# A change to a kernel

A Trainium2 kernel in Tile. Each change is traced through the code before it is run; then its result is given, and at the end why.

## The inputs

From the reference program:

~~~python
D_MODEL = 2048
BATCH = 1
SEQ = 256
DEPTH = 1
H_A = 8
KV_A = 2
HPG_A = H_A // KV_A
HD_A = 128
L_CMP = 32
STRIDE_CMP = 16
L_SEL = 64
N_SEL = 8
WIN_A = 512
H_B = 8
KV_B = 2
HPG_B = H_B // KV_B
HD_B = 64
WIN_B = 128
H_C = 4
HD_C = 128
BLK_C = 256
TOPK_C = 3
Q_BLOCK = 128
GATHER_CHUNK = 64
N_GROUPS = 4
EXP_PER_GROUP = 8
N_EXPERTS = N_GROUPS * EXP_PER_GROUP
D_EXPERT = 256
TOPK_EXPERT = 2
LN_EPS = 1e-5
NEG_INF = -1e30
Q_A_W = H_A * HD_A
KV_A_W = 3 * 2 * KV_A * HD_A
GATE_A_W = 3 * H_A
Q_B_W = H_B * HD_B
KV_B_W = KV_B * HD_B
C_W = H_C * HD_C
MERGE_W = 3 * D_MODEL
IN_WIDTHS = (Q_A_W, KV_A_W, GATE_A_W, Q_B_W, KV_B_W, KV_B_W, C_W, C_W, C_W, MERGE_W)
D_IN = sum(IN_WIDTHS)
kernel_name = 'hybrid_nsa_swa_moba_hmoe'
~~~

The reference program's inputs, by name, type and shape:

~~~text
x: float32 [1, 256, 2048]
w_in: float32 [1, 2048, 11032]
nsa_cmp_pos: float32 [1, 2, 32, 128]
nsa_cmp_w: float32 [1, 2, 32, 128, 128]
sink_b: float32 [1, 8]
w_br_a: float32 [1, 1024, 2048]
w_br_b: float32 [1, 512, 2048]
w_br_c: float32 [1, 512, 2048]
w_out: float32 [1, 2048, 2048]
ln1_g: float32 [1, 2048]
ln1_b: float32 [1, 2048]
w_group: float32 [1, 2048, 4]
b_group: float32 [1, 4]
w_router: float32 [1, 2048, 32]
b_router: float32 [1, 32]
w_gate: float32 [1, 32, 2048, 256]
w_up: float32 [1, 32, 2048, 256]
w_down: float32 [1, 32, 256, 2048]
ln2_g: float32 [1, 2048]
ln2_b: float32 [1, 2048]
~~~

## The kernel

This version passes the check below. Parts that the changes do not touch are left out, as marked.

~~~python
import math
from contextlib import ExitStack
import concourse.bass as bass
import concourse.tile as tile
from concourse import mybir
from concourse.masks import make_identity
from concourse._compat import with_exitstack
F32 = mybir.dt.float32
F32R = mybir.dt.float32r
I32 = mybir.dt.int32
AF = mybir.ActivationFunctionType
ALU = mybir.AluOpType
AX = mybir.AxisListType
PSUM = bass.MemoryType.PSUM
P = 128
T = 256
NB = 2
D = 2048
KD = D // P
# ... lines 20 to 24 left out
ALPHA = 2.0 ** 0.25
NE = 32
DE = 256
CAP = 64
MAX_EXT = 7
NRING0 = 1
NRING = 10
V_SLC, V_WIN, V_B, V_C, V_G = 0, 256, 512, 640, 1152
@with_exitstack
def hybrid_layer(ctx, tc, ins, out, taps=None):
    nc = tc.nc
    ve, sc, pe, gp = nc.vector, nc.scalar, nc.tensor, nc.gpsimd
    def tap(name, ap):
        if taps and name in taps:
            nc.sync.dma_start(out=taps[name], in_=ap)
# ... lines 40 to 42 left out
    def const(shape, nm, dt=F32):
        return cst.tile([P, *shape], dt, name=nm)
    def iota(nm, shape, pattern, base, mult):
        t = const(shape, nm)
        gp.iota(t, pattern=pattern, base=base, channel_multiplier=mult, allow_small_or_imprecise_dtypes=True)
        return t
    ring0 = ctx.enter_context(tc.tile_pool(name="ring0", bufs=1, side="left"))
    phase_a = ExitStack()
    w_pool = phase_a.enter_context(tc.tile_pool(name="wst", bufs=2, side="right", reuse_waits="tile"))
    o_pool = phase_a.enter_context(tc.tile_pool(name="oT", bufs=1, side="right", reuse_waits="tile"))
    psa_stack = ExitStack()
    psa = psa_stack.enter_context(tc.tile_pool(name="psa", bufs=1, space=PSUM, reuse_waits="tile"))
    psb_stack = ExitStack()
    psb = psb_stack.enter_context(tc.tile_pool(name="psb", bufs=1, space=PSUM, reuse_waits="tile"))
    xg_stack = ExitStack()
    xg = xg_stack.enter_context(tc.tile_pool(name="xg", bufs=1, side="left", reuse_waits="tile"))
    z_stack = ExitStack()
    zp = z_stack.enter_context(tc.tile_pool(name="zp", bufs=1, side="right", reuse_waits="tile"))
    def psum_mm(name):
        return psa.tile([P, 512], F32, tag="mm", bufs=4, name=name)
    def split(hi, lo, src):
        sc.copy(out=hi, in_=src)
        ve.tensor_tensor(out=lo, in0=src, in1=hi.bitcast(F32), op=ALU.subtract)
# ... lines 66 to 89 left out
    gp.iota(dist, pattern=[[-P, 2], [-1, P]], base=P, channel_multiplier=1, allow_small_or_imprecise_dtypes=True)
    mask = zp.tile([P, 2, P], F32, name="mask")
    gp.memset(mask, 0.0)
    gp.affine_select(out=mask[:, 0, :], in_=mask[:, 0, :], pattern=[[1, P]], compare_op=ALU.is_gt,
                     fill=-BIG, base=0, channel_multiplier=-1)
    gp.affine_select(out=mask[:, 1, :], in_=mask[:, 1, :], pattern=[[-1, P]], compare_op=ALU.is_ge,
                     fill=-BIG, base=0, channel_multiplier=1)
# ... lines 97 to 99 left out
    gp.iota(distc, pattern=[[P, 2], [-16, 15]], base=-31, channel_multiplier=1, allow_small_or_imprecise_dtypes=True)
    ve.tensor_scalar(out=okc, in0=distc, scalar1=0.0, scalar2=None, op0=ALU.is_ge)
    ve.tensor_scalar(out=maskc, in0=okc, scalar1=1.0, scalar2=BIG, op0=ALU.subtract, op1=ALU.mult)
# ... lines 103 to 106 left out
    for par in range(2):
        gp.affine_select(out=sel_k, in_=sel_k, pattern=[[-1, 30]], compare_op=ALU.not_equal, fill=1.0,
                         base=-32 * par, channel_multiplier=1)
# ... lines 110 to 115 left out
    def project(dst, scale=1.0):
# ... lines 117 to 119 left out
        ps = psum_mm(f"psz{i}")
        for k in range(KD):
            for j, (a, c) in enumerate(((wh, xh), (wh, xl), (wl, xh))):
                pe.matmul(ps[:, :T], a[:, k, :], c[:, k, :], start=(k == 0 and j == 0),
                          stop=(k == KD - 1 and j == 2))
        sc.activation(out=dst, in_=ps[:, :T], func=AF.Copy, scale=scale)
    def zt(nm, nblk, tag=None, bufs=1):
# ... lines 127 to 129 left out
    gp.memset(cin_all[:, :, :, 30:32], 0.0)
    for kv in range(2):
# ... lines 132 to 135 left out
        for g in range(2):
            win = t[:, g, :].rearrange("p (n l) -> p l n", l=16)
            for h in range(2):
                ve.tensor_tensor(
                    out=src[:, 16 * h:16 * h + 16, 15 * g:15 * g + 15], in0=win[:, :, h:h + 15],
                    in1=pos_sb[:, kv, 16 * h:16 * h + 16].unsqueeze(2).to_broadcast([P, 16, 15]), op=ALU.add)
        cin.append(src)
    psc = psb.tile([P, 512], F32, tag="o", bufs=1, name="pscmp")
    def cmp_chunk(c):
        raw = load_chunk(ins["cmpw"][c], [2, 8, P], f"cw{c}")
        for l2 in range(4):
            for kv in range(2):
                for par in range(2):
                    q = 32 * (2 * kv + par)
                    l = 8 * c + 2 * l2 + par
                    pe.matmul(psc[q:q + 32, 0:P], cin[kv][:, l, :], raw[:, kv, 2 * l2 + par, :],
# ... lines 152 to 157 left out
    ve.tensor_copy(out=csum, in_=psc[:, 0:P])
# ... lines 159 to 164 left out
    ve.tensor_copy(out=kcmp.rearrange("p g n -> p (g n)"), in_=psk[:, 0:30])
    ve.tensor_copy(out=vcmp.rearrange("p g d -> p (g d)"), in_=psk[:, P:3 * P])
    vs = zp.tile([P, NB, NVT * NV], F32, tag="vs", name="vs")
    def project_tok(evac, src, ncol, name, ah=xh, al=xl, k0=0, nk=KD):
        pss = [psum_mm(f"ps{name}_{tb}") for tb in range(NB)]
        for c in range(nk // 4):
            wh, wl = split_chunk(src[c], 4, ncol, f"{name}_{c}")
            for tb in range(NB):
                t = slice(tb * P, tb * P + P)
                for k4 in range(4):
                    k = k0 + 4 * c + k4
                    for j, (a, b) in enumerate(((ah, wh), (ah, wl), (al, wh))):
                        pe.matmul(pss[tb][:, :ncol], a[:, k, t], b[:, k4, :], start=(k == k0 and j == 0),
                                  stop=(k == k0 + nk - 1 and j == 2))
        for tb in range(NB):
            evac(tb, pss[tb])
    for n in range(NVT):
        project_tok(lambda tb, p_: sc.copy(out=vs[:, tb, n * NV:(n + 1) * NV], in_=p_[:, :NV]), ins["wv"][n], NV, f"v{n}")
    ge = zp.tile([P, NB, 8, 3], F32, name="ge")
    glog = vs[:, :, V_G:V_G + 24].rearrange("p b (h c) -> p b h c", c=3)
    sc.activation(out=ge, in_=glog, func=AF.Exp, scale=-1.0)
    ve.tensor_scalar(out=ge, in0=ge, scalar1=1.0, scalar2=None, op0=ALU.add)
# ... lines 187 to 191 left out
    def attn_probs(name, q, k, bias, bias0, sink=None, gate=None):
        ps = psb.tile([P, 512], F32, tag="s", bufs=2, name=f"ps_{name}")
        pe.matmul(ps[:, 0:P], q[:, 0:P], k[:, 0:P], start=True, stop=True)
        pe.matmul(ps[:, P:3 * P], q[:, P:2 * P], k[:, 0:2 * P], start=True, stop=True)
# ... lines 196 to 198 left out
        ve.tensor_tensor_reduce(out=s[:, 0:P], in0=ps[:, 0:P], in1=bias0, scale=1.0, scalar=init,
                                op0=ALU.add, op1=ALU.max, accum_out=st[:, 0:1])
        ve.tensor_tensor_reduce(out=s[:, P:3 * P], in0=ps[:, P:3 * P], in1=bias, scale=1.0, scalar=init,
                                op0=ALU.add, op1=ALU.max, accum_out=st[:, 1:2])
        ve.tensor_scalar(out=st[:, 2:4], in0=st[:, 0:2], scalar1=-1.0, scalar2=None, op0=ALU.mult)
        sc.activation(out=s[:, 0:P], in_=s[:, 0:P], func=AF.Exp, bias=st[:, 2:3], accum_out=st[:, 4:5])
        last_exp[0] = sc.activation(out=s[:, P:3 * P], in_=s[:, P:3 * P], func=AF.Exp, bias=st[:, 3:4],
                                    accum_out=st[:, 5:6])
        if sink is not None:
            last_exp[0] = sc.activation(out=st[:, 6:8], in_=st[:, 2:4], func=AF.Exp, bias=sink)
            ve.tensor_tensor(out=st[:, 4:6], in0=st[:, 4:6], in1=st[:, 6:8], op=ALU.add)
        if gate is not None:
            ve.tensor_tensor(out=st[:, 4:6], in0=st[:, 4:6], in1=gate, op=ALU.mult)
        ve.reciprocal(out=st[:, 4:6], in_=st[:, 4:6])
        ve.tensor_scalar(out=s[:, 0:P], in0=s[:, 0:P], scalar1=st[:, 4:5], scalar2=None, op0=ALU.mult)
        ve.tensor_scalar(out=s[:, P:3 * P], in0=s[:, P:3 * P], scalar1=st[:, 5:6], scalar2=None, op0=ALU.mult)
# ... lines 215 to 218 left out
        sc.copy(out=pT, in_=pt[:, 0:3 * P])
# ... lines 220 to 223 left out
    def evac_o(po, p0, p1, chunk):
        sc.copy(out=oh_[p0:p1, chunk, :], in_=po[p0:p1, :T])
        ve.tensor_tensor(out=ol_[p0:p1, chunk, :], in0=po[p0:p1, :T],
                         in1=oh_[p0:p1, chunk, :].bitcast(F32), op=ALU.subtract)
    def cmp_probs(i, q):
        g = i // 4
        ps = psb.tile([P, 512], F32, tag="s", bufs=2, name=f"psc{i}")
        pv = ps[:, 0:30].rearrange("p (b n) -> p b n", b=2)
        for tb in range(NB):
# ... lines 233 to 235 left out
        ve.scalar_tensor_tensor(out=s, in0=distc, scalar=-(2.0 ** -(i + 1)), in1=pv, op0=ALU.mult, op1=ALU.add)
        ve.tensor_tensor(out=s, in0=s, in1=maskc, op=ALU.add)
        ve.tensor_reduce(out=mx, in_=s, axis=AX.X, op=ALU.max)
        ve.tensor_tensor(out=s, in0=s, in1=mx.unsqueeze(2).to_broadcast([P, 2, 15]), op=ALU.subtract)
        last_exp[0] = sc.activation(out=s, in_=s, func=AF.Exp)
        ve.tensor_reduce(out=mx, in_=s, axis=AX.X, op=ALU.add)
        ve.tensor_tensor(out=mx, in0=mx, in1=ge[:, :, i, 0], op=ALU.mult)
        ve.reciprocal(out=mx, in_=mx)
        ve.tensor_tensor(out=s, in0=s, in1=okc, op=ALU.mult)
        ve.tensor_tensor(out=s, in0=s, in1=mx.unsqueeze(2).to_broadcast([P, 2, 15]), op=ALU.mult)
        pt = psb.tile([P, 512], F32, tag="t", bufs=1, name=f"ptc{i}")
        for tb in range(NB):
            pe.transpose(pt[0:15, tb * P:(tb + 1) * P], s[:, tb, :], ident)
        cT = zp.tile([P, T], F32, tag="cT", bufs=2, name=f"cT{i}")
        sc.copy(out=cT[0:15, :], in_=pt[0:15, 0:T])
        return cT
    qb = []
    for i in range(8):
# ... lines 254 to 256 left out
        if i < 4:
            if i % 2 == 0:
                qb2 = zt(f"qb{i}", 2, "q2", 2)
            qb.append(qb2[:, i % 2])
# ... lines 261 to 267 left out
        bias = zp.tile([P, 2, P], F32, tag="bias", bufs=2, name=f"bias{i}")
        ve.scalar_tensor_tensor(out=bias[:, 1, :], in0=dist[:, 1, :], scalar=-slope, in1=mask[:, 1, :],
                                op0=ALU.mult, op1=ALU.add)
        ve.tensor_scalar(out=bias[:, 0, :], in0=dist[:, 0, :], scalar1=-slope, scalar2=None, op0=ALU.mult)
        biasw = zp.tile([P, 2, P], F32, tag="biasw", bufs=2, name=f"biasw{i}")
        ve.scalar_tensor_tensor(out=biasw, in0=dist, scalar=-slope, in1=mask, op0=ALU.mult, op1=ALU.add)
        bf = bias.rearrange("p a b -> p (a b)")
        bwf = biasw.rearrange("p a b -> p (a b)")
        b0 = bias[:, 1, :]
# ... lines 277 to 279 left out
        for br, (kt, vo) in enumerate(((kslc, V_SLC), (kwin, V_WIN))):
            pT = attn_probs(f"a{br}_{i}", qa[:, 0], kt[:, g], bf, b0, gate=ge[:, :, i, br + 1])
            c0 = vo + g * P
            attn_out(po, pT, vs[:, 0, c0:c0 + P], vs[:, 1, c0:c0 + P], False, br == 1)
# ... lines 284 to 287 left out
        c0 = V_B + 64 * g
        attn_out(po[h0:h0 + 64], pT, vs[:, 0, c0:c0 + 64], vs[:, 1, c0:c0 + 64], True, True)
        evac_o(po, h0, h0 + 64, 8 + r4)
        if i % 2 == 1:
# ... lines 292 to 294 left out
            c0 = V_C + c * P
            attn_out(po, pT, vs[:, 0, c0:c0 + P], vs[:, 1, c0:c0 + P], True, True)
            evac_o(po, 0, P, 12 + c)
    z_stack.close()
    psb_stack.close()
    wrg = const([KD, 36], "wrg")
    rbias = const([36], "rbias")
    g1T, b1T = const([KD], "g1T"), const([KD], "b1T")
    ones = const([P], "ones")
    gp.memset(ones, 1.0)
    nc.sync.dma_start(out=wrg, in_=ins["wr"])
    nc.sync.dma_start(out=rbias, in_=ins["br"].partition_broadcast(P))
    nc.sync.dma_start(out=g1T, in_=ins["ln1_gT"])
    nc.sync.dma_start(out=b1T, in_=ins["ln1_bT"])
    psc_stack = ExitStack()
    psc = psc_stack.enter_context(tc.tile_pool(name="psc", bufs=1, space=PSUM, reuse_waits="tile"))
    mp = phase_a.enter_context(tc.tile_pool(name="mp", bufs=1, side="right", reuse_waits="tile"))
    mh = mp.tile([P, KD, T], F32R, name="mTh")
    ml = mp.tile([P, KD, T], F32R, name="mTl")
    gm = {}
    def gate_tile(n, b):
        i = 3 * n + b
        t = xg.tile([P, NB, 512], F32, tag="gm", bufs=6, name=f"gm{i}")
        project_tok(lambda tb, p_: sc.copy(out=t[:, tb, :], in_=p_), ins["wg"][i], 512, f"g{i}")
# ... lines 319 to 322 left out
    rtmp = mp.tile([P, KD, 36], F32, name="rtmp")
    rsum = mp.tile([P, 2, 36], F32, name="rsum")
    ve.tensor_tensor(out=rtmp, in0=wrg, in1=b1T.unsqueeze(2).to_broadcast([P, KD, 36]), op=ALU.mult)
    ve.tensor_reduce(out=rsum[:, 0, :], in_=rtmp.rearrange("p k c -> p c k"), axis=AX.X, op=ALU.add)
    ve.tensor_tensor(out=wrg, in0=wrg, in1=g1T.unsqueeze(2).to_broadcast([P, KD, 36]), op=ALU.mult)
    ve.tensor_reduce(out=rsum[:, 1, :], in_=wrg.rearrange("p k c -> p c k"), axis=AX.X, op=ALU.add)
    prs = psc.tile([P, 2, 512], F32, tag="tr", bufs=1, name="prs")
    pe.matmul(prs[:, 0, 0:72], ones, rsum.rearrange("p a c -> p (a c)"), start=True, stop=True)
    ve.tensor_tensor(out=rbias, in0=rbias, in1=prs[:, 0, 0:36], op=ALU.add)
    ve.tensor_scalar(out=rsum[:, 1, :], in0=prs[:, 0, 36:72], scalar1=1.0 / D, scalar2=None, op0=ALU.mult)
    ve.tensor_tensor(out=wrg, in0=wrg, in1=rsum[:, 1:2, :].to_broadcast([P, KD, 36]), op=ALU.subtract)
    for n in range(4):
        for b, (k0, nk) in enumerate(((0, 8), (8, 4), (12, 4))):
            g = gm[n, b]
            sg = sc.activation(out=g, in_=g, func=AF.Sigmoid)
            tc.add_manual_dep(sg.ins, last_exp[0].ins.name,
                              mybir.DependencyInfo(mybir.DependencyClass.NoSync, mybir.DependencyReason.DATA),
                              reason="one table switch")
            def merge(tb, p_):
                ve.tensor_tensor(out=g[:, tb], in0=g[:, tb], in1=p_, op=ALU.mult)
                if b:
                    ve.tensor_tensor(out=gm[n, 0][:, tb], in0=gm[n, 0][:, tb], in1=g[:, tb], op=ALU.add)
            project_tok(merge, ins["wbr"][n][k0 // 4:], 512, f"b{n}{b}", oh_, ol_, k0, nk)
        pt = psc.tile([P, 4, T], F32, tag="tr", bufs=1, name=f"psm{n}")
        for tb in range(NB):
            for d in range(4):
                pe.transpose(pt[:, d, tb * P:(tb + 1) * P], gm[n, 0][:, tb, d * P:(d + 1) * P], ident)
        split(mh[:, 4 * n:4 * n + 4, :], ml[:, 4 * n:4 * n + 4, :], pt)
        if n < 2:
            for b in range(3):
                gate_tile(n + 2, b)
    xg_stack.close()
    e1 = ctx.enter_context(tc.tile_pool(name="e1", bufs=1, side="left", reuse_waits="tile"))
    r = e1.tile([P, NB, D], F32, name="res")
    st1 = const([NB, 4, 6], "st1")
    eps = const([1], "eps")
    warm = const([1], "warm")
    gp.memset(eps, EPS)
    pl = [psc.tile([P, 36], F32, tag=f"lg{tb}", bufs=1, name=f"pl{tb}") for tb in range(NB)]
    for n in range(4):
        xt = mp.tile([P, NB, 512], F32, tag="xt", bufs=2, name=f"xt{n}")
        nc.sync.dma_start(out=xt, in_=ins["x"][:, :, n * 512:(n + 1) * 512].rearrange("b p f -> p b f"))
        cs = slice(n * 512, n * 512 + 512)
        def residual(tb, p_):
            ve.scalar_tensor_tensor(out=r[:, tb, cs], in0=xt[:, tb], scalar=ALPHA, in1=p_, op0=ALU.mult, op1=ALU.add)
            ve.bn_stats(out=st1[:, tb, n, :], in_=r[:, tb, cs])
        project_tok(residual, ins["wo"][n], 512, f"o{n}", mh, ml)
        if n == 2:
            sc.activation(out=warm, in_=st1[:, 0, 2, 1:2], func=AF.Sqrt, scale=0.0, bias=eps)
        pt = psc.tile([P, 4, T], F32, tag="tr", bufs=1, name=f"psr{n}")
        rT = mp.tile([P, 4, T], F32, tag="rT", bufs=1, name=f"rT{n}")
        for tb in range(NB):
            t = slice(tb * P, tb * P + P)
# ... lines 376 to 384 stand in the diff
        rs = small([NB, 2], f"rs{nm}")
        for tb in range(NB):
            ve.bn_aggr(out=mv[:, tb, :], in_=st[:, tb, :, :])
        sc.activation(out=rs[:, :, 0], in_=mv[:, :, 1], func=AF.Sqrt, bias=eps)
        ve.reciprocal(out=rs[:, :, 0], in_=rs[:, :, 0])
        return mv, rs
    mv1, rs1 = norm_stats(st1, "1")
    ve.scalar_tensor_tensor(out=rs1[:, :, 1], in0=mv1[:, :, 0], scalar=-1.0, in1=rs1[:, :, 0], op0=ALU.mult, op1=ALU.mult)
    rev = iota("rev", [8], [[-1, 8]], 8, 0)
    lg = small([NB, 36], "lg")
    for tb in range(NB):
        ve.scalar_tensor_tensor(out=lg[:, tb, :], in0=pl[tb], scalar=rs1[:, tb, 0:1], in1=rbias, op0=ALU.mult, op1=ALU.add)
    gl_, el = lg[:, :, 0:4], lg[:, :, 4:36].rearrange("p b (g e) -> p b g e", g=4)
    def rev_bc(n, shape):
        t = rev[:, 8 - n:8]
        for _ in range(len(shape) - 2):
            t = t.unsqueeze(1)
        return t.to_broadcast(shape)
    class FirstMax:
        def __init__(self, src, nm):
            self.src, self.shape = src, list(src.shape)
            self.m = small(self.shape[1:-1] + [1], f"m_{nm}")
            self.k = small(self.shape[1:], f"k_{nm}")
            self.km = small(self.shape[1:-1] + [1], f"km_{nm}")
        def steps(self):
            n = self.shape[-1]
            return [
                lambda: ve.tensor_reduce(out=self.m, in_=self.src, axis=AX.X, op=ALU.max),
                lambda: ve.tensor_tensor(out=self.k, in0=self.src, in1=self.m.to_broadcast(self.shape), op=ALU.is_equal),
                lambda: ve.tensor_tensor(out=self.k, in0=self.k, in1=rev_bc(n, self.shape), op=ALU.mult),
                lambda: ve.tensor_reduce(out=self.km, in_=self.k, axis=AX.X, op=ALU.max),
                lambda: ve.tensor_tensor(out=self.k, in0=self.k, in1=self.km.to_broadcast(self.shape), op=ALU.is_equal),
            ]
    el2 = small([NB, 4, 8], "el2")
    f1, f2, fg = FirstMax(el, "e1"), FirstMax(el2, "e2"), FirstMax(gl_, "g")
    for a_, b_ in zip(f1.steps(), fg.steps()):
        a_()
        b_()
    ve.scalar_tensor_tensor(out=el2, in0=f1.k, scalar=-2.0 * BIG, in1=el, op0=ALU.mult, op1=ALU.add)
    for a_ in f2.steps():
        a_()
    gb = fg.k.unsqueeze(3).to_broadcast([P, NB, 4, 8])
    asg = small([NB, 4, 8], "asg")
    ve.tensor_tensor(out=asg, in0=f1.k, in1=f2.k, op=ALU.add)
# ... lines 429 to 520 stand in the diff
    def glu(pg, nslot, wsl, nm):
        hs = rp.tile([P, DE], F32, tag="hs", bufs=2, name=f"hs{nm}")
        sc.activation(out=hs[:nslot], in_=pg[:nslot, 0:DE], func=AF.Silu)
        ve.scalar_tensor_tensor(out=hs[:nslot], in0=hs[:nslot], scalar=wsl[:nslot, 0:1], in1=pg[:nslot, DE:2 * DE],
                                op0=ALU.mult, op1=ALU.mult)
        pt = psm.tile([P, 512], F32, tag="sm", bufs=1, name=f"pth{nm}")
        for f in range(2):
            pe.transpose(pt[:, f * nslot:(f + 1) * nslot], hs[:nslot, f * P:(f + 1) * P], ident[:nslot, :nslot])
        hT = rp.tile([P, 2, P], F32, tag="hT", bufs=2, name=f"hT{nm}")
        ve.tensor_copy(out=hT[:, :, :nslot], in_=pt[:, 0:2 * nslot].rearrange("p (f s) -> p f s", f=2))
        return hT
    def back_onehot(ps, nslot, split_at, nm):
        wsl = rp.tile([P, 2], F32, tag="wsl", bufs=2, name=f"wsl{nm}")
        GT = rp.tile([P, T], F32R, tag="GT", bufs=2, name=f"GT{nm}")
        for (p0, p1, col) in split_at:
            ve.tensor_copy(out=wsl[p0:p1, 0:1], in_=ps[p0:p1, col:col + 1])
        ve.tensor_copy(out=wsl[:nslot, 1:2], in_=ps[:nslot, NE:NE + 1])
        ve.tensor_scalar(out=GT[:nslot], in0=iott[:nslot], scalar1=wsl[:nslot, 1:2], scalar2=None, op0=ALU.is_equal)
        return wsl, GT
    def gather(G, nsl, dsts, nm):
        for k2 in range(KD // 2):
            ps = psm.tile([P, 2, T], F32, tag="xt", bufs=2, name=f"psx{nm}{k2}")
            for kk in range(2):
                k = 2 * k2 + kk
                for tb in range(NB):
                    for j, xx in enumerate((x1h, x1l)):
                        pe.matmul(ps[:, kk, :nsl], xx[:, tb, k * P:(k + 1) * P], G[:, tb, :nsl],
                                  start=(tb == 0 and j == 0), stop=(tb == 1 and j == 1))
            for q, dst in enumerate(dsts):
                for kk in range(2):
                    k = 2 * k2 + kk
                    src = ps[:, kk, q * P:(q + 1) * P]
                    if (q + kk) % 2 == 0:
                        sc.activation(out=dst[:, k, :], in_=src, func=AF.Identity, scale=g1T[:, k:k + 1], bias=b1T[:, k:k + 1])
# ... lines 555 to 608 stand in the diff
        ve.tensor_copy(out=cum[:, 0, :], in_=ext)
        cur = 0
        for sft in (1, 2, 4, 8, 16):
            ve.tensor_copy(out=cum[:, 1 - cur, 0:sft], in_=cum[:, cur, 0:sft])
            ve.tensor_tensor(out=cum[:, 1 - cur, sft:], in0=cum[:, cur, sft:], in1=cum[:, cur, 0:NE - sft], op=ALU.add)
            cur = 1 - cur
        incl = cum[:, cur, :]
        ve.tensor_tensor(out=prev, in0=incl, in1=ext, op=ALU.subtract)
# ... lines 617 to 623 stand in the diff
            v = rp.tile([P, 8], F32, tag="ov", bufs=1, name="ov")
            ei = rp.tile([P, 1], I32, tag="oei", bufs=1, name="oei")
            ve.tensor_scalar(out=ohe, in0=prev, scalar1=jt, scalar2=None, op0=ALU.is_le)
            ve.scalar_tensor_tensor(out=ohe, in0=incl, scalar=jt, in1=ohe, op0=ALU.is_gt, op1=ALU.mult)
            def pick(dst, src):
                ve.tensor_tensor(out=tmp, in0=ohe, in1=src, op=ALU.mult)
                ve.tensor_reduce(out=dst, in_=tmp, axis=AX.X, op=ALU.add)
            pick(v[:, 0:1], eidx)
            pick(v[:, 1:2], prev)
            ve.tensor_copy(out=ei, in_=v[:, 0:1])
            ve.tensor_tensor(out=v[:, 1:2], in0=jt, in1=v[:, 1:2], op=ALU.subtract)
            ve.tensor_scalar(out=v[:, 1:2], in0=v[:, 1:2], scalar1=1.0, scalar2=float(CAP), op0=ALU.add, op1=ALU.mult)
            cj = rp.tile([P, NB, NE + 1], F32, tag="ocj", bufs=1, name="ocj")
            ve.tensor_copy(out=cj[:, :, NE:NE + 1], in_=comb[:, :, NE:NE + 1])
            ve.memset(cj[:, :, 0:NE], 0.0)
            G = rp.tile([P, NB, 4 * CAP], F32R, tag="G", bufs=2, name="Gx")
            ve.tensor_scalar(out=G.rearrange("p b (a s) -> p b a s", a=4),
                             in0=iot.unsqueeze(1).unsqueeze(1).to_broadcast([P, NB, 4, CAP]), scalar1=0.0, scalar2=None,
                             op0=ALU.mult)
            for tb in range(NB):
                pick(v[:, 2:3], posm[:, tb, :])
                ve.tensor_tensor(out=v[:, 2:3], in0=v[:, 2:3], in1=v[:, 1:2], op=ALU.subtract)
                ve.tensor_scalar(out=G[:, tb, 0:CAP], in0=iot, scalar1=v[:, 2:3], scalar2=None, op0=ALU.is_equal)
                pick(cj[:, tb, 0:1], comb[:, tb, 0:NE])
            reg = nc.sync.value_load(ei[0:1, 0:1], min_val=0, max_val=NE - 1)
            xo = gather_x("xo")
            gather(G, 4 * CAP, [xo], "ox")
            ps = psm.tile([P, 512], F32, tag="sm", bufs=1, name="pslo")
            for tb in range(NB):
# ... lines 653 to 691 stand in the diff
    x = np.asarray(inputs["x"])[0]
    w_in = np.asarray(inputs["w_in"])[0]
    A = {}
    A["x"] = f(x.reshape(NB, P, D))
    A["xT"] = f(x.T.reshape(KD, P, T).transpose(1, 0, 2))
    qa, kva, ga = 0, 1024, 2560
    qb, kb, vb, qc, kc, vc, gmo = 2584, 3096, 3224, 3352, 3864, 4376, 4888
    kv = lambda br, w, g: kva + ((br * 2 + w) * 2 + g) * 128
    starts = [kv(0, 0, 0), kv(0, 0, 1), kv(0, 1, 0), kv(0, 1, 1), kv(1, 0, 0), kv(1, 0, 1), kv(2, 0, 0), kv(2, 0, 1)]
    blocks = [np.arange(s, s + 128) for s in starts + [kb]]
    for i in range(8):
        blocks.append(np.arange(qa + 128 * i, qa + 128 * i + 128))
        if i < 4:
            blocks.append(np.concatenate([np.arange(qb + 64 * h, qb + 64 * h + 64) for h in (i, 4 + i)]))
        if i % 2 == 1:
            blocks.append(np.arange(kc + 64 * (i - 1), kc + 64 * (i - 1) + 128))
            blocks.append(np.arange(qc + 64 * (i - 1), qc + 64 * (i - 1) + 128))
    cols = np.concatenate(blocks)
    A["wz"] = f(w_in[:, cols].reshape(KD, P, NZ, P).transpose(2, 1, 0, 3))
    vcols = np.concatenate([np.arange(kv(1, 1, 0), kv(1, 1, 0) + 256), np.arange(kv(2, 1, 0), kv(2, 1, 0) + 256),
                            np.arange(vb, vb + 128), np.arange(vc, vc + 512), np.arange(ga, ga + 24)])
    A["wv"] = f(w_in[:, vcols].reshape(4, 4, P, NVT, NV).transpose(3, 0, 2, 1, 4))
    A["wg"] = f(w_in[:, gmo:].reshape(4, 4, P, 3, 4, 512).transpose(4, 3, 0, 2, 1, 5).reshape(12, 4, P, 4, 512))
    A["cmpw"] = f(np.asarray(inputs["nsa_cmp_w"])[0].reshape(2, 4, 8, P, P).transpose(1, 3, 0, 2, 4))
    A["pos"] = f(np.asarray(inputs["nsa_cmp_pos"])[0].transpose(2, 0, 1))
    A["sink"] = f(np.asarray(inputs["sink_b"])[0])
    rows_b = np.concatenate([np.arange(64 * h, 64 * h + 64) for i in range(4) for h in (i, 4 + i)])
# ... lines 719 to 723 left out
    for n in ("ln1_g", "ln1_b", "ln2_g", "ln2_b"):
        A[n] = f(np.asarray(inputs[n]).reshape(1, D))
    for n in ("ln1_g", "ln1_b"):
        A[n + "T"] = f(A[n].reshape(KD, P).T)
    wr = np.concatenate([np.asarray(inputs["w_group"])[0], np.asarray(inputs["w_router"])[0]], 1)
    A["wr"] = f(wr.reshape(KD, P, 36).transpose(1, 0, 2))
    A["br"] = f(np.concatenate([np.asarray(inputs["b_group"])[0], np.asarray(inputs["b_router"])[0]]))
    wg = np.asarray(inputs["w_gate"])[0].reshape(NE, KD, P, DE)
    wu = np.asarray(inputs["w_up"])[0].reshape(NE, KD, P, DE)
    A["wgu"] = f(np.concatenate([wg, wu], -1).transpose(0, 2, 1, 3))
    A["wd"] = f(np.asarray(inputs["w_down"])[0].reshape(NE, 2, P, 2, 1024).transpose(0, 2, 3, 1, 4))
    return A
def kernel(**inputs):
# ... lines 737 to 740 left out
    ins = {n: nc.dram_tensor(n, a.shape, mybir.dt.from_np(a.dtype), kind="ExternalInput").ap() for n, a in arrays.items()}
    out = nc.dram_tensor("out", (NB, P, D), F32, kind="ExternalOutput").ap()
    with tile.TileContext(nc) as tc:
        hybrid_layer(tc, ins, out)
    r = run_bass_kernel_spmd(nc, [arrays], core_ids=[0])
    return r.results[0]["out"].reshape(1, T, D)
~~~

## The check

Each version is built for the chip and then run in the instruction-level simulator with its race detector on. The run must end, and the outputs must be finite and agree with the reference within bounds. A version can fail by a data race, a semaphore race, a deadlock, NaN or inf, wrong values, a read of memory that it has not written, or a refusal by the build. The simulator fills memory that was never written with NaN and refuses most reads of bytes that still belong to an earlier tile. Tile gives a tile its slot at its first write; tiles of one tag take their slots in the order in which the code first writes them, while other ready work may be reordered; a deadlock over slots is found when the kernel is built.

## Change 1, to the kernel above

~~~diff
--- before.py
+++ after.py
@@ -376,9 +376,30 @@
             for d in range(4):
                 pe.transpose(pt[:, d, t], r[:, tb, n * 512 + d * P:n * 512 + (d + 1) * P], ident)
             (sc.copy if tb else ve.tensor_copy)(out=rT[:, :, t], in_=pt[:, :, t])
+        for tb in range(NB):
             for d in range(4):
                 k = 4 * n + d
-                pe.matmul(pl[tb], rT[:, d, t], wrg[:, k, :], start=(k == 0), stop=(k == KD - 1))
+                pe.matmul(pl[tb], rT[:, d, tb * P:tb * P + P], wrg[:, k, :], start=(k == 0), stop=(k == KD - 1))
+    phase_a.close()
+    psc_stack.close()
+    psa_stack.close()
+    rp = ctx.enter_context(tc.tile_pool(name="rp", bufs=1, side="right", reuse_waits="tile"))
+    rg = ctx.enter_context(tc.tile_pool(name="rg", bufs=1, side="right", reuse_waits="tile"))
+    psm = ctx.enter_context(tc.tile_pool(name="psm", bufs=1, space=PSUM, reuse_waits="tile"))
+    ring_no = [0]
+    def ring(nm):
+        j = ring_no[0]
+        ring_no[0] += 1
+        if j % (NRING0 + NRING) < NRING0:
+            return ring0.tile([P, 2048], F32, tag="ring", bufs=NRING0, name=nm)
+        return rg.tile([P, 2048], F32, tag="ring", bufs=NRING, name=nm)
+    def gather_x(nm):
+        return rp.tile([P, KD, P], F32, tag="xe", bufs=3, name=nm)
+    def norm_row(nm):
+        t = gather_x(nm).rearrange("p a b -> p (a b)")
+        nc.sync.dma_start(out=t[0:1, :], in_=ins[nm])
+        gp.partition_broadcast(t, t[0:1, :])
+        return t
     small = const
     def norm_stats(st, nm):
         mv = small([NB, 2], f"mv{nm}")
@@ -429,92 +450,31 @@
     ve.tensor_tensor(out=asg, in0=asg, in1=gb, op=ALU.mult)
     tri = small([P], "tri")
     gp.affine_select(out=tri, in_=ones, pattern=[[1, P]], compare_op=ALU.is_gt, fill=0.0, base=0, channel_multiplier=-1)
-    iot = iota("iot", [CAP], [[1, CAP]], 0, 0)
+    iot = iota("iot", [CAP], [[1, CAP]], 1, 0)
     iott = iota("iott", [T], [[1, T]], 1, 0)
     af = asg.rearrange("p b g e -> p b (g e)")
-    pp = psc.tile([P, 3, NE], F32, tag="lg0", bufs=1, name="pp")
+    pp = psm.tile([P, 3, NE], F32, tag="sm", bufs=1, name="pp")
     pe.matmul(pp[:, 0, :], tri, af[:, 0, :], start=True, stop=True)
     pe.matmul(pp[:, 1, :], ones, af[:, 0, :], start=True, stop=False)
     pe.matmul(pp[:, 1, :], tri, af[:, 1, :], start=False, stop=True)
     posm = small([NB, NE], "posm")
     ve.scalar_tensor_tensor(out=posm, in0=pp[:, 0:2, :], scalar=1.0, in1=af, op0=ALU.add, op1=ALU.mult)
-    ve.tensor_scalar(out=posm, in0=posm, scalar1=1.0, scalar2=None, op0=ALU.subtract)
-    x1h = e1.tile([P, NB, D], F32R, name="x1h")
-    x1l = e1.tile([P, NB, D], F32R, name="x1l")
-    for n in range(4):
-        c = slice(n * 512, n * 512 + 512)
-        for tb in range(NB):
-            sc.activation(out=x1h[:, tb, c], in_=r[:, tb, c], func=AF.Identity, scale=rs1[:, tb, 0:1], bias=rs1[:, tb, 1:2])
-            sc.activation(out=r[:, tb, c], in_=r[:, tb, c], func=AF.Identity, scale=rs1[:, tb, 0:1], bias=rs1[:, tb, 1:2])
-            (gp if tb else ve).tensor_tensor(out=x1l[:, tb, c], in0=r[:, tb, c], in1=x1h[:, tb, c].bitcast(F32), op=ALU.subtract)
-    gex = small([NB, 4], "gex")
-    gw = small([NB, 1], "gw")
-    ve.tensor_tensor(out=gex, in0=gl_, in1=fg.m.to_broadcast([P, NB, 4]), op=ALU.subtract)
-    sc.activation(out=gex, in_=gex, func=AF.Exp)
-    ve.tensor_reduce(out=gw, in_=gex, axis=AX.X, op=ALU.add)
-    w2 = small([NB, 4, 1], "w2")
-    w1 = small([NB, 4, 1], "w1")
-    ve.tensor_tensor(out=w2, in0=f2.m, in1=f1.m, op=ALU.subtract)
-    sc.activation(out=w2, in_=w2, func=AF.Exp)
-    ve.tensor_scalar(out=w1, in0=w2, scalar1=1.0, scalar2=None, op0=ALU.add)
-    ve.tensor_tensor(out=w1, in0=w1, in1=gw.unsqueeze(2).to_broadcast([P, NB, 4, 1]), op=ALU.mult)
-    ve.reciprocal(out=w1, in_=w1)
-    ve.tensor_tensor(out=w2, in0=w2, in1=w1, op=ALU.mult)
-    for f_, w_ in ((f1, w1), (f2, w2)):
-        ve.tensor_tensor(out=f_.k, in0=f_.k, in1=w_.to_broadcast([P, NB, 4, 8]), op=ALU.mult)
-    ve.tensor_tensor(out=f1.k, in0=f1.k, in1=f2.k, op=ALU.add)
-    comb = small([NB, NE + 1], "comb")
-    ve.tensor_tensor(out=comb[:, :, 0:NE].rearrange("p b (g e) -> p b g e", g=4), in0=f1.k, in1=gb, op=ALU.mult)
-    gp.iota(comb[:, :, NE:NE + 1], pattern=[[P, NB], [0, 1]], base=1, channel_multiplier=1,
-            allow_small_or_imprecise_dtypes=True)
-    pc = psc.tile([P, NE], F32, tag="lg1", bufs=1, name="pc")
-    pe.matmul(pc, ones, af[:, 0, :], start=True, stop=False)
-    pe.matmul(pc, ones, af[:, 1, :], start=False, stop=True)
-    cnt = small([NE], "cnt")
-    ext = small([NE], "ext")
-    n_ext = small([1], "n_ext")
-    n_ext_i = small([1], "n_ext_i", I32)
-    ve.tensor_copy(out=cnt, in_=pc)
-    ve.tensor_scalar(out=ext, in0=cnt, scalar1=float(CAP), scalar2=None, op0=ALU.is_gt)
-    for m in (2, 3):
-        ve.scalar_tensor_tensor(out=ext, in0=cnt, scalar=float(m * CAP), in1=ext, op0=ALU.is_gt, op1=ALU.add)
-    ve.tensor_reduce(out=n_ext, in_=ext, axis=AX.X, op=ALU.add)
-    ve.tensor_copy(out=n_ext_i, in_=n_ext)
-    tap("posm", posm)
-    tap("comb", comb)
-    phase_a.close()
-    psc_stack.close()
-    psa_stack.close()
-    rp = ctx.enter_context(tc.tile_pool(name="rp", bufs=1, side="right", reuse_waits="tile"))
-    ring_no = [0]
-    def ring(nm):
-        j = ring_no[0]
-        ring_no[0] += 1
-        if j % (NRING0 + NRING) < NRING0:
-            return ring0.tile([P, 2048], F32, tag="ring", bufs=NRING0, name=nm)
-        return rp.tile([P, 2048], F32, tag="ring", bufs=NRING, name=nm)
-    def gather_x(nm):
-        return rp.tile([P, KD, P], F32, tag="xe", bufs=3, name=nm)
-    def norm_row(nm):
-        t = gather_x(nm).rearrange("p a b -> p (a b)")
-        nc.sync.dma_start(out=t[0:1, :], in_=ins[nm])
-        gp.partition_broadcast(t, t[0:1, :])
-        return t
-    psm = ctx.enter_context(tc.tile_pool(name="psm", bufs=1, space=PSUM, reuse_waits="tile"))
     def slots_of(G, nslot, nm):
         ps = psm.tile([P, 512], F32, tag="sm", bufs=1, name=f"psl{nm}")
         for tb in range(NB):
             pe.matmul(ps[:nslot, 0:NE + 1], G[:, tb, :].bitcast(F32), comb[:, tb, :], start=(tb == 0), stop=(tb == NB - 1))
         return ps
-    def combine_back(y_h, y_l, GT, nslot, hf, nm):
-        for tb in range(NB):
-            ps = psm.tile([P, 2, 512], F32, tag="sc", bufs=1, name=f"psy{nm}{tb}{hf}")
-            for n in range(2):
+    def combine_back(y_h, y_l, GT, nslot, c0, ncol, nm, done=None):
+        for tb in range(NB):
+            ps = psm.tile([P, 2, 512], F32, tag="sc", bufs=1, name=f"psy{nm}{tb}{c0}")
+            for n in range(ncol // 512):
                 for j, y in enumerate((y_h, y_l)):
                     pe.matmul(ps[:, n, :], GT[:nslot, tb * P:(tb + 1) * P], y[:nslot, n * 512:(n + 1) * 512],
                               start=(j == 0), stop=(j == 1))
-            c = slice(hf * 1024, hf * 1024 + 1024)
-            ve.tensor_tensor(out=r[:, tb, c], in0=r[:, tb, c], in1=ps.rearrange("p a b -> p (a b)"), op=ALU.add)
+            c = slice(c0, c0 + ncol)
+            ve.tensor_tensor(out=r[:, tb, c], in0=r[:, tb, c], in1=ps.rearrange("p a b -> p (a b)")[:, 0:ncol], op=ALU.add)
+            if done:
+                done(tb)
     def y_half(nm):
         return (rp.tile([P, 1024], F32R, tag="yh", bufs=2, name=f"yh{nm}"),
                 rp.tile([P, 1024], F32R, tag="yl", bufs=2, name=f"yl{nm}"))
@@ -555,54 +515,118 @@
                     else:
                         ve.tensor_scalar(out=dst[:, k, :], in0=src, scalar1=g1T[:, k:k + 1], scalar2=b1T[:, k:k + 1],
                                          op0=ALU.mult, op1=ALU.add)
-    ln1_g, ln1_b = norm_row("ln1_g"), norm_row("ln1_b")
-    for n in range(4):
-        c = slice(n * 512, n * 512 + 512)
-        for tb in range(NB):
-            ve.scalar_tensor_tensor(out=r[:, tb, c], in0=r[:, tb, c], scalar=ALPHA, in1=ln1_g[:, c], op0=ALU.mult, op1=ALU.mult)
-            ve.scalar_tensor_tensor(out=r[:, tb, c], in0=ln1_b[:, c], scalar=ALPHA, in1=r[:, tb, c], op0=ALU.mult, op1=ALU.add)
-    for qd in range(NE // 4):
+    def onehots(qd):
         G = rp.tile([P, NB, 4 * CAP], F32R, tag="G", bufs=2, name=f"G{qd}")
         ve.tensor_tensor(
             out=G.rearrange("p b (e s) -> p b e s", e=4),
             in0=iot.unsqueeze(1).unsqueeze(1).to_broadcast([P, NB, 4, CAP]),
             in1=posm[:, :, 4 * qd:4 * qd + 4].unsqueeze(3).to_broadcast([P, NB, 4, CAP]), op=ALU.is_equal)
-        xe = [gather_x(f"xe{qd}{q}") for q in range(2)]
-        gather(G, 4 * CAP, xe, f"{qd}")
+        return G
+    def load_gu(e0):
+        ws = []
+        for c in range(4):
+            for e in range(2):
+                w = ring(f"wgu{e0 + e}_{c}")
+                nc.sync.dma_start(out=w, in_=ins["wgu"][e0 + e, :, 4 * c:4 * c + 4, :].rearrange("p k f -> p (k f)"))
+                ws.append(w)
+        return ws
+    def load_d(e, c0, ncol):
+        w = ring(f"wd{e}_{c0}").rearrange("p (f d) -> p f d", f=2)[:, :, 0:ncol]
+        nc.sync.dma_start(out=w, in_=ins["wd"][e, :, c0 // 1024, :, c0 % 1024:c0 % 1024 + ncol])
+        return w
+    def pair_up(e0, xe, wsl, ws, nm):
+        pg = psm.tile([P, 512], F32, tag="gu", bufs=1, name=f"pg{nm}")
+        for c in range(4):
+            for k4 in range(4):
+                k = 4 * c + k4
+                for e in range(2):
+                    pe.matmul(pg[e * CAP:(e + 1) * CAP, :], xe[:, k, e * CAP:(e + 1) * CAP],
+                              ws[2 * c + e][:, k4 * 512:(k4 + 1) * 512], start=(k == 0), stop=(k == KD - 1))
+        return glu(pg, P, wsl, nm)
+    def pair_down(wdn, hT, GT, c0, ncol, nm, done=None):
+        y_h, y_l = y_half(f"{nm}{c0}")
+        ps = psm.tile([P, 2, 512], F32, tag="dn", bufs=1, name=f"psd{nm}{c0}")
+        for n in range(ncol // 512):
+            for f in range(2):
+                for e in range(2):
+                    pe.matmul(ps[e * CAP:(e + 1) * CAP, n, :], hT[:, f, e * CAP:(e + 1) * CAP],
+                              wdn[e][:, f, n * 512:n * 512 + 512], start=(f == 0), stop=(f == 1))
+        split(y_h[:, 0:ncol], y_l[:, 0:ncol], ps.rearrange("p a b -> p (a b)")[:, 0:ncol])
+        combine_back(y_h, y_l, GT, P, c0, ncol, nm, done)
+    G0 = onehots(0)
+    x1h = e1.tile([P, NB, D], F32R, name="x1h")
+    x1l = e1.tile([P, NB, D], F32R, name="x1l")
+    for n in range(4):
+        c = slice(n * 512, n * 512 + 512)
+        for tb in range(NB):
+            sc.activation(out=x1h[:, tb, c], in_=r[:, tb, c], func=AF.Identity, scale=rs1[:, tb, 0:1], bias=rs1[:, tb, 1:2])
+            sc.activation(out=r[:, tb, c], in_=r[:, tb, c], func=AF.Identity, scale=rs1[:, tb, 0:1], bias=rs1[:, tb, 1:2])
+            (gp if tb else ve).tensor_tensor(out=x1l[:, tb, c], in0=r[:, tb, c], in1=x1h[:, tb, c].bitcast(F32), op=ALU.subtract)
+    xe0 = [gather_x(f"xe0{q}") for q in range(2)]
+    gather(G0, 4 * CAP, xe0, "0")
+    gex = small([NB, 4], "gex")
+    gw = small([NB, 1], "gw")
+    ve.tensor_tensor(out=gex, in0=gl_, in1=fg.m.to_broadcast([P, NB, 4]), op=ALU.subtract)
+    sc.activation(out=gex, in_=gex, func=AF.Exp)
+    ve.tensor_reduce(out=gw, in_=gex, axis=AX.X, op=ALU.add)
+    w2 = small([NB, 4, 1], "w2")
+    w1 = small([NB, 4, 1], "w1")
+    ve.tensor_tensor(out=w2, in0=f2.m, in1=f1.m, op=ALU.subtract)
+    sc.activation(out=w2, in_=w2, func=AF.Exp)
+    ve.tensor_scalar(out=w1, in0=w2, scalar1=1.0, scalar2=None, op0=ALU.add)
+    ve.tensor_tensor(out=w1, in0=w1, in1=gw.unsqueeze(2).to_broadcast([P, NB, 4, 1]), op=ALU.mult)
+    ve.reciprocal(out=w1, in_=w1)
+    ve.tensor_tensor(out=w2, in0=w2, in1=w1, op=ALU.mult)
+    for f_, w_ in ((f1, w1), (f2, w2)):
+        ve.tensor_tensor(out=f_.k, in0=f_.k, in1=w_.to_broadcast([P, NB, 4, 8]), op=ALU.mult)
+    ve.tensor_tensor(out=f1.k, in0=f1.k, in1=f2.k, op=ALU.add)
+    comb = small([NB, NE + 1], "comb")
+    ve.tensor_tensor(out=comb[:, :, 0:NE].rearrange("p b (g e) -> p b g e", g=4), in0=f1.k, in1=gb, op=ALU.mult)
+    gp.iota(comb[:, :, NE:NE + 1], pattern=[[P, NB], [0, 1]], base=1, channel_multiplier=1,
+            allow_small_or_imprecise_dtypes=True)
+    pc = psm.tile([P, NE], F32, tag="sm", bufs=1, name="pc")
+    pe.matmul(pc, ones, af[:, 0, :], start=True, stop=False)
+    pe.matmul(pc, ones, af[:, 1, :], start=False, stop=True)
+    cnt = small([NE], "cnt")
+    ext = small([NE], "ext")
+    n_ext = small([1], "n_ext")
+    n_ext_i = small([1], "n_ext_i", I32)
+    ve.tensor_copy(out=cnt, in_=pc)
+    ve.tensor_scalar(out=ext, in0=cnt, scalar1=float(CAP), scalar2=None, op0=ALU.is_gt)
+    for m in (2, 3):
+        ve.scalar_tensor_tensor(out=ext, in0=cnt, scalar=float(m * CAP), in1=ext, op0=ALU.is_gt, op1=ALU.add)
+    ve.tensor_reduce(out=n_ext, in_=ext, axis=AX.X, op=ALU.add)
+    ve.tensor_copy(out=n_ext_i, in_=n_ext)
+    total = nc.values_load(n_ext_i[0:1, 0:1], min_val=0, max_val=MAX_EXT)
+    def residual_init():
+        ln1_g, ln1_b = norm_row("ln1_g"), norm_row("ln1_b")
+        for n in range(4):
+            c = slice(n * 512, n * 512 + 512)
+            for tb in range(NB):
+                ve.scalar_tensor_tensor(out=r[:, tb, c], in0=r[:, tb, c], scalar=ALPHA, in1=ln1_g[:, c],
+                                        op0=ALU.mult, op1=ALU.mult)
+                ve.scalar_tensor_tensor(out=r[:, tb, c], in0=ln1_b[:, c], scalar=ALPHA, in1=r[:, tb, c],
+                                        op0=ALU.mult, op1=ALU.add)
+    for qd in range(NE // 4):
+        G = onehots(qd) if qd else G0
+        if qd:
+            xe = [gather_x(f"xe{qd}{q}") for q in range(2)]
+            gather(G, 4 * CAP, xe, f"{qd}")
+        else:
+            xe = xe0
         for q in range(2):
             e0 = 4 * qd + 2 * q
             nm = f"p{e0}"
             ps = slots_of(G[:, :, q * P:(q + 1) * P], P, nm)
             wsl, GT = back_onehot(ps, P, ((0, CAP, e0), (CAP, P, e0 + 1)), nm)
-            pg = psm.tile([P, 512], F32, tag="gu", bufs=1, name=f"pg{nm}")
-            for c in range(4):
-                wc = []
-                for e in range(2):
-                    w = ring(f"wgu{e0 + e}_{c}")
-                    nc.sync.dma_start(out=w, in_=ins["wgu"][e0 + e, :, 4 * c:4 * c + 4, :].rearrange("p k f -> p (k f)"))
-                    wc.append(w)
-                for k4 in range(4):
-                    k = 4 * c + k4
-                    for e in range(2):
-                        pe.matmul(pg[e * CAP:(e + 1) * CAP, :], xe[q][:, k, e * CAP:(e + 1) * CAP],
-                                  wc[e][:, k4 * 512:(k4 + 1) * 512], start=(k == 0), stop=(k == KD - 1))
-            hT = glu(pg, P, wsl, nm)
-            for hf in range(2):
-                wdn = []
-                for e in range(2):
-                    w = ring(f"wd{e0 + e}_{hf}")
-                    nc.sync.dma_start(out=w, in_=ins["wd"][e0 + e, :, hf].rearrange("p f d -> p (f d)"))
-                    wdn.append(w)
-                y_h, y_l = y_half(f"{nm}{hf}")
-                ps = psm.tile([P, 2, 512], F32, tag="dn", bufs=1, name=f"psd{nm}{hf}")
-                for n in range(2):
-                    for f in range(2):
-                        for e in range(2):
-                            pe.matmul(ps[e * CAP:(e + 1) * CAP, n, :], hT[:, f, e * CAP:(e + 1) * CAP],
-                                      wdn[e][:, f * 1024 + n * 512:f * 1024 + n * 512 + 512], start=(f == 0), stop=(f == 1))
-                split(y_h, y_l, ps.rearrange("p a b -> p (a b)"))
-                combine_back(y_h, y_l, GT, P, hf, nm)
-    total = nc.values_load(n_ext_i[0:1, 0:1], min_val=0, max_val=MAX_EXT)
+            ws = load_gu(e0)
+            if e0 == NE - 2:
+                break
+            hT = pair_up(e0, xe[q], wsl, ws, nm)
+            if e0 == 0:
+                residual_init()
+            for c0 in (0, 1024):
+                pair_down([load_d(e0 + e, c0, 1024) for e in range(2)], hT, GT, c0, 1024, nm)
     with tc.If(total > 0):
         cum = small([2, NE], "cum")
         prev = small([NE], "prev")
@@ -617,7 +641,7 @@
         jt = small([1], "jt")
         ve.memset(jt, 0.0)
         eidx = small([NE], "eidx")
-        ve.tensor_copy(out=eidx[:, 0:NE], in_=iot[:, 0:NE])
+        ve.tensor_scalar(out=eidx, in0=iot[:, 0:NE], scalar1=1.0, scalar2=None, op0=ALU.subtract)
         with tc.For_i(0, total, 1):
             ohe = rp.tile([P, NE], F32, tag="ohe", bufs=1, name="ohe")
             tmp = rp.tile([P, NE], F32, tag="otmp", bufs=1, name="otmp")
@@ -653,39 +677,48 @@
                 pe.matmul(ps[:CAP, 0:NE + 1], G[:, tb, 0:CAP].bitcast(F32), cj[:, tb, :], start=(tb == 0), stop=(tb == NB - 1))
             wsl, GT = back_onehot(ps, CAP, ((0, CAP, 0),), "ox")
             pg = psm.tile([P, 512], F32, tag="gu", bufs=1, name="pgo")
-            for c in range(4):
-                w = ring(f"wguo{c}")
-                nc.sync.dma_start(out=w, in_=ins["wgu"][bass.ds(reg, 1), :, 4 * c:4 * c + 4, :].rearrange("e p k f -> p (e k f)"))
-                for k4 in range(4):
-                    k = 4 * c + k4
-                    pe.matmul(pg[:CAP, :], xo[:, k, 0:CAP], w[:, k4 * 512:(k4 + 1) * 512], start=(k == 0), stop=(k == KD - 1))
+            for c in range(8):
+                w = rp.tile([P, 2, 512], F32, tag="yh", bufs=2, name=f"wguo{c}")
+                nc.sync.dma_start(out=w, in_=ins["wgu"][bass.ds(reg, 1), :, 2 * c:2 * c + 2, :].rearrange("e p k f -> p (e k) f"))
+                for k2 in range(2):
+                    k = 2 * c + k2
+                    pe.matmul(pg[:CAP, :], xo[:, k, 0:CAP], w[:, k2, :], start=(k == 0), stop=(k == KD - 1))
             hT = glu(pg, CAP, wsl, "ox")
-            for hf in range(2):
-                w = ring(f"wdo{hf}")
-                nc.sync.dma_start(out=w, in_=ins["wd"][bass.ds(reg, 1), :, hf].rearrange("e p f d -> p (e f d)"))
-                y_h, y_l = y_half(f"ox{hf}")
-                ps = psm.tile([P, 2, 512], F32, tag="dn", bufs=1, name=f"psdo{hf}")
-                for n in range(2):
-                    for f in range(2):
-                        pe.matmul(ps[:CAP, n, :], hT[:, f, :CAP], w[:, f * 1024 + n * 512:f * 1024 + n * 512 + 512],
-                                  start=(f == 0), stop=(f == 1))
-                split(y_h[:CAP], y_l[:CAP], ps[:CAP].rearrange("p a b -> p (a b)"))
-                combine_back(y_h, y_l, GT, CAP, hf, "ox")
+            for c0 in range(0, D, 512):
+                w = rp.tile([P, 2, 512], F32, tag="yl", bufs=2, name=f"wdo{c0}")
+                nc.sync.dma_start(out=w, in_=ins["wd"][bass.ds(reg, 1), :, c0 // 1024, :, c0 % 1024:c0 % 1024 + 512].rearrange("e p f d -> p (e f) d"))
+                y_h, y_l = y_half(f"ox{c0}")
+                ps = psm.tile([P, 2, 512], F32, tag="dn", bufs=1, name=f"psdo{c0}")
+                for f in range(2):
+                    pe.matmul(ps[:CAP, 0, :], hT[:, f, :CAP], w[:, f, :], start=(f == 0), stop=(f == 1))
+                split(y_h[:CAP, 0:512], y_l[:CAP, 0:512], ps[:CAP, 0])
+                combine_back(y_h, y_l, GT, CAP, c0, 512, "ox")
             ve.tensor_scalar(out=jt, in0=jt, scalar1=1.0, scalar2=None, op0=ALU.add)
+    wlast = [[load_d(NE - 2 + e, n * 512, 512) for e in range(2)] for n in range(4)]
     ln2_g, ln2_b = norm_row("ln2_g"), norm_row("ln2_b")
     st2 = small([NB, 4, 6], "st2")
-    for tb in range(NB):
-        for n in range(4):
+    hT = pair_up(NE - 2, xe[1], wsl, ws, nm)
+    sc.activation(out=warm, in_=hT[:, 0, 0:1], func=AF.Sqrt, scale=0.0, bias=eps)
+    for n in range(4):
+        def stats(tb, n=n):
             ve.bn_stats(out=st2[:, tb, n, :], in_=r[:, tb, n * 512:(n + 1) * 512])
+        pair_down(wlast[n], hT, GT, n * 512, 512, nm, stats)
     mv2, rs2 = norm_stats(st2, "2")
-    for tb in range(NB):
-        for n in range(4):
-            c = slice(n * 512, n * 512 + 512)
-            ve.scalar_tensor_tensor(out=r[:, tb, c], in0=r[:, tb, c], scalar=mv2[:, tb, 0:1], in1=ln2_g[:, c],
-                                    op0=ALU.subtract, op1=ALU.mult)
-            ve.scalar_tensor_tensor(out=r[:, tb, c], in0=r[:, tb, c], scalar=rs2[:, tb, 0:1], in1=ln2_b[:, c],
-                                    op0=ALU.mult, op1=ALU.add)
-            nc.sync.dma_start(out=out[tb, :, c], in_=r[:, tb, c])
+    ve.scalar_tensor_tensor(out=rs2[:, :, 1], in0=mv2[:, :, 0], scalar=-1.0, in1=rs2[:, :, 0], op0=ALU.mult, op1=ALU.mult)
+    for n in range(4):
+        c = slice(n * 512, n * 512 + 512)
+        for tb in range(NB):
+            if n == 3 and tb:
+                continue
+            v = r[:, tb, c]
+            ve.scalar_tensor_tensor(out=v, in0=v, scalar=mv2[:, tb, 0:1], in1=ln2_g[:, c], op0=ALU.subtract, op1=ALU.mult)
+            ve.scalar_tensor_tensor(out=v, in0=v, scalar=rs2[:, tb, 0:1], in1=ln2_b[:, c], op0=ALU.mult, op1=ALU.add)
+            nc.sync.dma_start(out=out[tb, :, c], in_=v)
+    c, v = slice(1536, 2048), r[:, 1, 1536:2048]
+    sc.activation(out=v, in_=v, func=AF.Identity, scale=rs2[:, 1, 0:1], bias=rs2[:, 1, 1:2])
+    gp.tensor_tensor(out=v, in0=v, in1=ln2_g[:, c], op=ALU.mult)
+    gp.tensor_tensor(out=v, in0=v, in1=ln2_b[:, c], op=ALU.add)
+    nc.sync.dma_start(out=out[1, :, c], in_=v)
 def pack(inputs):
     import numpy as np
     f = lambda a: np.ascontiguousarray(a)
~~~

### Trace

1. The hunks, in order.
 - Router: the `pl` matmuls move into their own `tb` loop. `phase_a`, `psc_stack` and `psa_stack` close right after, and `rp`, `rg` and `psm` open. The ring moves from `rp` to `rg`.
 - `iot` base goes from 0 to 1, the subtraction of 1 from `posm` goes, and `pp` and `pc` move to `psm` tag "sm".
 - `combine_back` takes `c0, ncol, done`.
 - New helpers `onehots`, `load_gu`, `load_d`, `pair_up`, `pair_down`, `residual_init`. The x1 split, the first gather and the weights are reordered.
 - The last pair (`e0 == NE - 2`) breaks after `load_gu`.
 - `eidx` becomes `iot` minus 1.
 - Overflow body: weights go into tags "yh" and "yl" as [P, 2, 512] tiles.
 - Tail: `wlast`, `ln2` rows, `pair_up`, four `pair_down` calls of 512 columns, new norm order.

2. Router matmuls. `rT[:, d, tb * P:tb * P + P]` is the range the two copies wrote. `pl[0]` and `pl[1]` have separate tags, hence separate banks, and k runs 0 to 15 with start only at 0. This closes.

3. Does `in0=pl[tb]` come after `psc_stack.close()`? It does: `lg` is computed below the close. The first writer in `psm` is `pp`, by `pe.matmul(pp[:, 0, :], tri, af[:, 0, :])`. `af` is `asg`, which comes from `f1.k`, from `el`, from `lg`, from `pl`. So no new PSUM write can precede the read of `pl`; the `xt` gather needs `posm`, which is later still. The bytes are intact by data dependence. Whether the pool objects object to the late read is not printed.

4. Index base. Assigned tokens have `posm` = rank + 1 and unassigned ones 0. `iot` is 1..64, so rank 0 matches slot 0, rank 63 slot 63, and 0 matches nothing. In overflow, `v[:, 1:2]` is (jt - prev + 1)·64. With jt = prev, rank 64 gives 65 - 64 = 1, slot 0; an unassigned token gives -64. `eidx` is 0..31. All consistent.

5. PSUM total. "sm" 1 bank, "xt" 2, "sc" 2, "dn" 2, "gu" 1: 8 banks, the Trainium skill's size for a partition. `pp` holds 96 floats and fits "sm". `pp[:, 1, :]` opens after `pp[:, 0, :]` has finished, so the cleared bits hurt nothing.

6. "xe", 3 buffers. `xe00` and `xe01` take two, `ln1_g` the third. `ln1_b` needs `xe00`, last read in `pair_up` of pair 0, which stands before `residual_init()`. At the end `xe71` is held, `xo` uses one and is done, then `ln2_g` and `ln2_b` use the other two. No cycle.

7. Is there a ring cycle at the tail? Each full pair takes 8 + 4 = 12 tiles; 15 pairs make 180. `ws` of the last pair is j = 180..187, with 187 = 11·17 in `ring0`, so 7 sit in `rg`. `wlast` is j = 188..195, all in `rg`: three fit at once, five wait for `ws` tiles. Those are released by the matmuls of `pair_up(NE - 2, ...)`, which need only `ws`, `xe[1]` and "gu". They do not need `wlast` or the `ln2` rows queued behind it. The loads wait and then proceed.

8. Overflow tags. "yh" and "yl" tiles are 4096 bytes in both shapes. Per c0 the "yl" tag holds `w` and then `y_l`, two slots; the next `w` needs the first, whose matmuls are done. `split(y_h[:CAP, 0:512], ...)` reads `ps[:CAP, 0]`, written by two matmuls. Good.

9. Which `wsl` and `GT` does the tail use? The last qd trip sets `wsl, GT = back_onehot(ps, P, ((0, CAP, e0), (CAP, P, e0 + 1)), nm)` with nm = "p30", and breaks. Next in the same Python function, inside `with tc.If(total > 0)` and `with tc.For_i(0, total, 1)`, stands `wsl, GT = back_onehot(ps, CAP, ((0, CAP, 0),), "ox")`. A `with` body opens no scope and is traced once, whatever `total` is at run time. So both names are rebound to `wslox` and `GTox`. Before the change nothing read them after this block.

10. Following that to the tail. `hT = pair_up(NE - 2, xe[1], wsl, ws, nm)` calls `glu(pg, P, wsl, nm)` with nslot = 128. There `scalar=wsl[:nslot, 0:1]` reads 128 partitions of `wslox`. `back_onehot` with nslot = CAP wrote `wsl[0:64, 0:1]`, `wsl[:64, 1:2]` and `GT[:64]` only. Partitions 64..127 of `wslox` have no writer under that name. Tag "wsl" has 2 buffers and 16 pair tiles came before, so the slot last belonged to an earlier pair's tile.

11. The two runtime cases. With `total` = 0 the body is skipped, so none of the 128 partitions is written as `wslox`. With `total` of 1 or more, partitions 0..63 hold the overflow expert's weights, wrong for expert 30, and 64..127 are an earlier tile's. Both reach the same read. `combine_back(..., GT, P, ...)` repeats it with `GT[:nslot, ...]`, nslot = 128, of `GTox`. `nm`, `ws` and `xe` are not rebound, and `hT` is made anew.

12. Tail arithmetic. The bias column `rs2[:, :, 1]` is written before its Identity read. The last slice computes (r·rs - mean·rs)·g + b on the scalar engine and GpSimd, all in SBUF. Column 3 with tb = 1 is skipped in the loop and done once. `warm` reads a written column of `hT`. These close.

13. Weighing. The rebound `wsl` is certain on every schedule and for every value of `total`; its first effect is the `glu` of the last pair, reading bytes its tile never wrote. Were that read let through, the last two experts would get wrong weights and token maps, so wrong values rank second. The late read of `pl` is only a possibility at the build. The forecast is a refused read of unwritten or foreign bytes in the tail.

Verdict before the run: it reads memory that it has not written, or goes out of bounds (chance of passing: 5 in 100).

### Result

The version read memory that it had not written, or went out of bounds.

~~~text
RuntimeError: Attempt to read data for sbuf tensor wslox_8957 (id: 954) accessed memory that's potentially conflicting with
  - wslp28_8649 (line 493, id: 913)
~~~

## Trying a fix

Steps 9 and 10 found this: the tail's `wsl` is `wslox_8957` (id 954), whose partitions 64 to 127 have no writer, so its 128-partition read meets `wslp28_8649` (line 493, id 913), the slot's earlier tile. Overflow needs its own names for both tiles, covering `GT` too.

~~~diff
--- before.py
+++ after.py
@@ -676,5 +676,5 @@
             for tb in range(NB):
                 pe.matmul(ps[:CAP, 0:NE + 1], G[:, tb, 0:CAP].bitcast(F32), cj[:, tb, :], start=(tb == 0), stop=(tb == NB - 1))
-            wsl, GT = back_onehot(ps, CAP, ((0, CAP, 0),), "ox")
+            wslx, GTx = back_onehot(ps, CAP, ((0, CAP, 0),), "ox")
             pg = psm.tile([P, 512], F32, tag="gu", bufs=1, name="pgo")
             for c in range(8):
@@ -684,5 +684,5 @@
                     k = 2 * c + k2
                     pe.matmul(pg[:CAP, :], xo[:, k, 0:CAP], w[:, k2, :], start=(k == 0), stop=(k == KD - 1))
-            hT = glu(pg, CAP, wsl, "ox")
+            hT = glu(pg, CAP, wslx, "ox")
             for c0 in range(0, D, 512):
                 w = rp.tile([P, 2, 512], F32, tag="yl", bufs=2, name=f"wdo{c0}")
@@ -693,5 +693,5 @@
                     pe.matmul(ps[:CAP, 0, :], hT[:, f, :CAP], w[:, f, :], start=(f == 0), stop=(f == 1))
                 split(y_h[:CAP, 0:512], y_l[:CAP, 0:512], ps[:CAP, 0])
-                combine_back(y_h, y_l, GT, CAP, c0, 512, "ox")
+                combine_back(y_h, y_l, GTx, CAP, c0, 512, "ox")
             ve.tensor_scalar(out=jt, in0=jt, scalar1=1.0, scalar2=None, op0=ALU.add)
     wlast = [[load_d(NE - 2 + e, n * 512, 512) for e in range(2)] for n in range(4)]
~~~

The tail now reads the tiles of pair 30, written on all 128 partitions. They stay live across the overflow block, but tags "wsl" and "GT" have two buffers each and the body needs one, on the slot of pair 28, so no slot cycle follows. No space is added. `hT`, `ws`, `xe` and `nm` are sound. The remaining risk is a fault in the last pair's waiting loads or the new norm tail, which the refusal hid; it looks small. Chance of passing: 88 in 100.

The patched version passed the check.

The pass confirms that the tail works once `wsl` and `GT` keep their pair-30 tiles, and the postponed waits and new norm tail passed with it; the patched version was not run on a chip. The patch cures the fault and gives up nothing of the change. The two renamings were not tested apart. Tracing the overflow body inside a Python function of its own would also keep the names apart.

## Why change 1 failed

The rule that decides the case is Python name binding, from the code: `with tc.If(total > 0)` and `with tc.For_i(0, total, 1)` open no scope, so a name assigned in their bodies stays assigned below them. Before the change, the last pair finished inside the pair loop, and nothing read `wsl` or `GT` after the overflow block. The refusal of foreign bytes is the checker's. By the code a chip would be harmed too: experts 30 and 31 would take weights and token maps from `wslox` and `GTox`, finite but wrong (not run).

The trace in hindsight. The forecast was right, by the right cause; steps 9 and 10 decided it. The count of 16 "wsl" tiles before `wslox`, the 8 PSUM banks and the ring indices 180 to 187 and 188 to 195, three of which fit, all agree when recounted. The first result already showed that the late read of `pl` in step 3 did not stop the build; that doubt had rested on pool behaviour that is not printed. The message does not tell whether `total` was 0 in the run. The wrong values ranked second belong to the same rebinding, and the patched version is free of them.

To carry over. When a change postpones part of a loop body past a block that assigns the same Python names, check for each name read afterwards which tile it is bound to by then, and which partitions of that tile were written; a runtime `tc.If` or `tc.For_i` does not shield the name.
